# A change to a kernel

A Trainium2 kernel in Tile. Each change is traced through the code before it is run; then its result is given, and at the end why.

## The reference

~~~python
import numpy as np
def setup_inputs():
    batch, c, h, w = (16, 64, 64, 64)
    window_size = 8
    stride = 4
    return {'x': np.random.randn(batch, c, h, w).astype(np.float32), 'window_size': window_size, 'stride': stride}
def reference(x: np.ndarray, window_size: int, stride: int) -> np.ndarray:
    batch, c, h, w = x.shape
    n_h = (h - window_size) // stride + 1
    n_w = (w - window_size) // stride + 1
    result = np.zeros((batch, n_h, n_w, c, window_size, window_size), dtype=np.float32)
    for i in range(n_h):
        for j in range(n_w):
            h_start = i * stride
            w_start = j * stride
            result[:, i, j] = x[:, :, h_start:h_start + window_size, w_start:w_start + window_size].copy()
    return result
import numpy as _np_drawn
_drawn = setup_inputs
def setup_inputs():
    _np_drawn.random.seed(192896458)
    return _drawn()
~~~

## The kernel

This version passes the check below.

~~~python
from contextlib import ExitStack
import concourse.bass as bass
import concourse.tile as tile
from concourse import bass_utils, mybir
from concourse._compat import with_exitstack
@with_exitstack
def kernel_body(
    ctx: ExitStack,
    tc: tile.TileContext,
    x: bass.AP,
    window_size: int,
    stride: int,
    out: bass.AP,
):
    nc = tc.nc
    P = nc.NUM_PARTITIONS
    B, C, H, W = x.shape
    Bo, NH, NW, Co, WSo, WSo2 = out.shape
    WS = int(window_size)
    ST = int(stride)
    assert Bo == B and Co == C and WSo == WS and WSo2 == WS
    f32 = mybir.dt.float32
    CHI = P // B
    CLO = C // CHI
    assert CHI * B == P and CLO * CHI == C
    lpool = ctx.enter_context(tc.tile_pool(name="lpool", bufs=1))
    gpool = ctx.enter_context(tc.tile_pool(name="gpool", bufs=28))
    L = lpool.tile([P, CLO, H, W], f32)
    HHALF = H // 2
    x_v = x.rearrange("b (ch cl) h w -> b ch cl h w", ch=CHI)
    nc.scalar.dma_start(out=L[:, :, 0:HHALF, :], in_=x_v[:, :, :, 0:HHALF, :])
    nc.scalar.dma_start(out=L[:, :, HHALF:H, :], in_=x_v[:, :, :, HHALF:H, :])
    for i in range(NH):
        for j in range(NW):
            g = gpool.tile([P, CLO, WS, WS], f32, name="g")
            src = L[:, :, i * ST : i * ST + WS, j * ST : j * ST + WS]
            nc.vector.tensor_copy(out=g[:, :, :, :], in_=src)
            nc.sync.dma_start(out=out[:, i, j, :, :, :], in_=g[:, :, :, :])
_INS = ['x', 'window_size', 'stride']
_OUTS = [((16, 15, 15, 64, 8, 8), 'float32')]
_NUMBERS = {'window_size': 8, 'stride': 4}
def kernel(**inputs):
    import numpy as _np
    import concourse.bacc as _bacc
    import concourse.tile as _tile
    from concourse import mybir as _mybir
    from concourse.bass_utils import run_bass_kernel_spmd as _run
    nc = _bacc.Bacc("TRN2", target_bir_lowering=False, num_devices=1)
    arrays, args = {}, []
    for name in _INS:
        if name in _NUMBERS:
            args.append(_NUMBERS[name])
            continue
        a = _np.ascontiguousarray(inputs[name])
        if a.dtype.kind in "iu":
            a = a.astype(_np.int64)
        arrays[f"in_{name}_dram"] = a
        args.append(nc.dram_tensor(f"in_{name}_dram", a.shape, _mybir.dt.from_np(a.dtype), kind="ExternalInput").ap())
    for i, (shape, dtype) in enumerate(_OUTS):
        dt = _mybir.dt.from_np(_np.dtype(dtype))
        args.append(nc.dram_tensor(f"out_{i}_dram", shape, dt, kind="ExternalOutput").ap())
    with _tile.TileContext(nc) as tc:
        kernel_body(tc, *args)
    r = _run(nc, [arrays], core_ids=[0])
    got = tuple(r.results[0][f"out_{i}_dram"] for i in range(len(_OUTS)))
    return got[0]
~~~

## The check

Each version is built for the chip and then run in the instruction-level simulator with its race detector on. The run must end, and the outputs must be finite and agree with the reference within bounds. A version can fail by a data race, a semaphore race, a deadlock, NaN or inf, wrong values, a read of memory that it has not written, or a refusal by the build. The simulator fills memory that was never written with NaN and refuses most reads of bytes that still belong to an earlier tile. Tile gives a tile its slot at its first write; tiles of one tag take their slots in the order in which the code first writes them, while other ready work may be reordered; a deadlock over slots is found when the kernel is built.

## Change 1, to the kernel above

~~~diff
--- before.py
+++ after.py
@@ -20,22 +20,123 @@
     ST = int(stride)
     assert Bo == B and Co == C and WSo == WS and WSo2 == WS
     f32 = mybir.dt.float32
-    CHI = P // B
-    CLO = C // CHI
-    assert CHI * B == P and CLO * CHI == C
+    i32 = mybir.dt.int32
+    ALU = mybir.AluOpType
+    CH = 2
+    HQ = P // (B * CH)
+    CL = C // CH
+    RB = H // HQ
+    NSLOT = RB // ST
+    NWIN = NH * NW
+    CFREE = C * WS * WS
+    HP = P // CH
+    YB = 8
+    NY = B // YB
+    QP = YB * HQ
+    assert HQ == 4 and WS == 2 * ST and QP == 32 and NSLOT == 4
     lpool = ctx.enter_context(tc.tile_pool(name="lpool", bufs=1))
-    gpool = ctx.enter_context(tc.tile_pool(name="gpool", bufs=28))
-    L = lpool.tile([P, CLO, H, W], f32)
-    HHALF = H // 2
-    x_v = x.rearrange("b (ch cl) h w -> b ch cl h w", ch=CHI)
-    nc.scalar.dma_start(out=L[:, :, 0:HHALF, :], in_=x_v[:, :, :, 0:HHALF, :])
-    nc.scalar.dma_start(out=L[:, :, HHALF:H, :], in_=x_v[:, :, :, HHALF:H, :])
-    for i in range(NH):
-        for j in range(NW):
-            g = gpool.tile([P, CLO, WS, WS], f32, name="g")
-            src = L[:, :, i * ST : i * ST + WS, j * ST : j * ST + WS]
-            nc.vector.tensor_copy(out=g[:, :, :, :], in_=src)
-            nc.sync.dma_start(out=out[:, i, j, :, :, :], in_=g[:, :, :, :])
+    ipool = ctx.enter_context(tc.tile_pool(name="ipool", bufs=1))
+    gpool = ctx.enter_context(tc.tile_pool(name="gpool", bufs=1))
+    L = lpool.tile([P, CL, RB, W], f32)
+    x_v = x.rearrange("(y b) (ch cl) (hq r) w -> ch y hq b cl (r w)", y=NY, ch=CH, hq=HQ)
+    SMALL = 4
+    def load(eng, ch, y, q, c0, c1):
+        p0 = ch * HP + y * QP + q
+        eng.dma_start(out=L[p0 : p0 + QP - HQ + 1 : HQ, c0:c1, :, :], in_=x_v[ch, y, q, :, c0:c1, :])
+    for y in range(NY):
+        for q in range(HQ):
+            load(nc.sync, 0, y, q, SMALL, CL)
+            load(nc.gpsimd, 0, y, q, 0, SMALL)
+            load(nc.gpsimd, 1, y, q, 0, CL)
+    def itile(name):
+        return ipool.tile([P, 1], i32, name=name)
+    pi, tb, tq, tc_, th, idx, idx_y0, idx_y1, idx_lo, idx_hi = (
+        itile(n) for n in ("pi", "tb", "tq", "tc", "th", "idx", "idx_y0", "idx_y1", "idx_lo", "idx_hi")
+    )
+    FAR = float(2 * B * NWIN)
+    nc.gpsimd.iota(pi[:, :], pattern=[[0, 1]], base=0, channel_multiplier=1)
+    def bits(d, shift, mask):
+        nc.vector.tensor_scalar(out=d[:, :], in0=pi[:, :], scalar1=shift, scalar2=mask, op0=ALU.logical_shift_right, op1=ALU.bitwise_and)
+    def mul(d, a, m):
+        nc.vector.tensor_scalar(out=d[:, :], in0=a[:, :], scalar1=float(m), scalar2=None, op0=ALU.mult)
+    def tt(d, a, b, op):
+        nc.vector.tensor_tensor(out=d[:, :], in0=a[:, :], in1=b[:, :], op=op)
+    bits(tb, 2, B - 1)
+    bits(tq, 0, HQ - 1)
+    bits(tc_, 6, 1)
+    mul(tb, tb, NWIN)
+    mul(th, tq, NSLOT * NW)
+    tt(tb, tb, th, ALU.add)
+    mul(th, tc_, NW)
+    tt(idx, tb, th, ALU.add)
+    bits(th, 5, 1)
+    mul(th, th, FAR)
+    tt(idx_y0, idx, th, ALU.add)
+    nc.vector.tensor_scalar(out=th[:, :], in0=th[:, :], scalar1=-1.0, scalar2=FAR, op0=ALU.mult, op1=ALU.add)
+    tt(idx_y1, idx, th, ALU.add)
+    nc.vector.tensor_scalar(out=tq[:, :], in0=tq[:, :], scalar1=float(HQ - 1), scalar2=FAR, op0=ALU.is_equal, op1=ALU.mult)
+    tt(th, tc_, tq, ALU.mult)
+    tt(idx_hi, idx, th, ALU.add)
+    nc.vector.tensor_scalar(out=tc_[:, :], in0=tc_[:, :], scalar1=-1.0, scalar2=1.0, op0=ALU.mult, op1=ALU.add)
+    tt(th, tc_, tq, ALU.mult)
+    tt(idx_lo, tb, th, ALU.add)
+    mul(th, tc_, NW)
+    tt(idx_lo, idx_lo, th, ALU.add)
+    o_v = out.rearrange("b i j c r w -> (b i j) (c r w)")
+    nxt = [min(p + 1, 31) for p in range(32)]
+    NG = 4
+    G = [gpool.tile([P, C, WS, WS], f32, name=f"G{n}") for n in range(NG)]
+    def scatter(g, ix, j, s):
+        st = nc.gpsimd.indirect_dma_start(
+            out=o_v,
+            out_offset=bass.IndirectOffsetOnAxis(ap=ix[:, 0:1], axis=0),
+            in_=g.rearrange("p c r w -> p (c r w)"),
+            in_offset=None,
+            element_offset=(s * NW + j) * CFREE,
+            bounds_check=B * NWIN - 1,
+            oob_is_err=False,
+        )
+        tc.declare_no_dep(st.ins, group="stores", reason="each store writes rows of its own")
+        tc.add_to_no_dep_group("stores", st.ins)
+    def fill(g, half, s, j, lo, n, copies):
+        d = slice(half * HP + lo, half * HP + lo + n)
+        cols = slice(j * ST, j * ST + WS)
+        for ch in (half, 1 - half):
+            f = slice(ch * HP + lo, ch * HP + lo + n)
+            cs = slice(ch * CL, (ch + 1) * CL)
+            copy = copies[ch != half]
+            if s < NSLOT - 1:
+                copy(out=g[d, cs, :, :], in_=L[f, :, s * ST : s * ST + WS, cols])
+            else:
+                copy(out=g[d, cs, 0:ST, :], in_=L[f, :, s * ST : RB, cols])
+                nc.vector.stream_shuffle(out=g[d, cs, ST:WS, :], in_=L[f, :, 0:ST, cols], mask=nxt)
+    act, dve = nc.scalar.copy, nc.vector.tensor_copy
+    EARLY = 3
+    assert EARLY < NG
+    for t in range(NG):
+        for half in range(CH):
+            p0 = half * HP + (QP if t < EARLY else 0)
+            nc.vector.memset(G[t][p0 : p0 + QP, :, :, :], 0.0)
+    t = 0
+    for y in range(NY):
+        for j in range(EARLY):
+            for half in range(CH):
+                fill(G[t % NG], half, half, j, y * QP, QP, (act, dve))
+            scatter(G[t % NG], (idx_y0, idx_y1)[y], j, 0)
+            t += 1
+    units = [(j, s) for j in range(NW) for s in (0, 2) if s or j >= EARLY]
+    for j, s in units:
+        g = G[t % NG]
+        t += 1
+        if s == 0:
+            for half in range(CH):
+                fill(g, half, s + half, j, 0, HP, (act, dve))
+            scatter(g, idx, j, s)
+        else:
+            turn = j % 2
+            fill(g, turn, s, j, 0, HP, (act, act))
+            fill(g, 1 - turn, s + 1, j, 0, HP, (dve, dve))
+            scatter(g, (idx_hi, idx_lo)[turn], j, s)
 _INS = ['x', 'window_size', 'stride']
 _OUTS = [((16, 15, 15, 64, 8, 8), 'float32')]
 _NUMBERS = {'window_size': 8, 'stride': 4}
~~~

### Trace

1. The diff is one hunk. It replaces the layout and the loop.
- Constants: CH=2, HQ=4, CL=32, RB=16, NSLOT=4, NWIN=225, CFREE=4096, HP=64, NY=2, QP=32.
- `L` becomes [128,32,16,64] fp32. It is loaded by 24 DMAs with a partition step of 4.
- Ten [128,1] int32 index tiles are built by `iota` and VectorE ops.
- Four `G` tiles of [128,64,8,8] are filled by ScalarE copies, VectorE copies and `stream_shuffle`.
- Stores become indirect scatters on GpSimd in a no-dependency group, with `bounds_check=3599`.
- No PSUM and no explicit semaphores are used.

2. Space. `L` takes 32·16·64·4 = 131072 B. Four `G` tiles take 4·16384 = 65536 B, and the index tiles are small even padded. The total is about 193 KiB against about 208 KiB usable, so it fits.

Slots. Each `G` has its own name `G{n}`, and each index tile has its own `name`. If the tag follows the name, as it does for the default tag, each tile has one slot and `bufs=1` causes no wait.

3. Loads. Partition p = ch·64 + y·32 + 4b' + q.
- The slice `p0 : p0+29 : 4` has 8 partitions and matches the 8 values of b in `x_v[ch,y,q]`.
- ch 0 is covered by c 4:32 (sync) and c 0:4 (gpsimd). ch 1 is covered by c 0:32.
- Over y and q every partition and channel is written.
- The partition step is in dim 0. The Trainium skill, "DMA: Bandwidth & Descriptors", warns of partition steps in non-leading dims, which is not this case. It does not state whether a dim-0 step of 4 is accepted, so a build risk remains.
- Descriptor counts are 8×32 runs of 4096 B per DMA, which is small.

4. Indices.
- `tb` = (p>>2)&15 = y·8+b' = b, `tq` = q, `tc_` = p>>6 = half.
- `idx` = 225b + 60q + 15·half.
- The scatter adds `element_offset` = (15s+j) rows, so the row is 225b + 15(4q+half+s) + j, which is window i = 4q+s+half.
- All values stay below 2^24, so the fp32 ALU is exact: the maximum is about 3570+7200.
- Every tile is written before it is read: `pi` by iota, `th` by `mul`, and the rest by `bits` or `tt`.

5. Masked indices.
- `th` = bit 5 · 7200, so `idx_y0` pushes the y=1 partitions out of range and `idx_y1` pushes the y=0 partitions out.
- `tq` becomes 7200 where q==3. `idx_hi` = `idx` + half·`tq`, which drops q=3 in half 1. That is window i = 12+2+1 = 15, which does not exist since NH=15.
- `tc_` becomes 1−half. `idx_lo` = `tb` + (1−half)·`tq` + 15(1−half), where `tb` already holds 225b+60q. Half 0 therefore carries slot s+1 and drops q=3, and half 1 carries slot s.
- With turn=0, `fill(g,0,s)` and `fill(g,1,s+1)` pair with `idx_hi`. With turn=1, `fill(g,1,s)` and `fill(g,0,s+1)` pair with `idx_lo`. Both pairings agree.

6. Can the offset carry a valid index past the bound, or a masked index back inside it?
- Largest valid row, s=2: b=15, q=3, slot 2, j=14 gives 3375+180+30+14 = 3599, equal to the bound.
- For s=0: 3375+180+15+14 = 3584.
- Masked indices are at least 7200, so they are out of range whether or not the check includes the offset.

7. Fill values.
- For destination half h, the loop takes ch=h (same partitions) and ch=1−h (source shifted by 64). It writes channels ch·32 onward from `L[f]`, where f has the same b and q. All 64 channels are written.
- For slot s<3, rows 4s..4s+8 stay within 16 (s=2 gives 8:16).
- For slot 3, rows 12:16 are copied, and the lower four rows come from rows 0:4 of partition p+1, which is q+1 of the same b when q<3.
- When q=3, the shuffle brings another batch's data or a clamped partition 31. This is finite, written data in a dropped row.
- `nxt` has 32 entries and the operand has 64 partitions. The result is right if the mask applies to each group of 32.

8. Operand legality.
- The start partitions are 0, 32, 64 and 96.
- Copies with shifted partitions have one input, so the two-input quadrant hazard in the Trainium skill, "VectorE: DVE Perf Modes", does not arise. The `tt` inputs all start at partition 0.
- In the s=2 units, `(act, act)` puts a 64-partition shifted copy on ScalarE, and `stream_shuffle` with ch≠half moves 64 partitions from 64:128 to 0:64 or the reverse.
- The Trainium skill, "GPSIMD Engine Reference", says free any-quadrant routing needs at most 32 active partitions. A half-to-half move of 64 is a narrower routing, and whether it is allowed is not stated. This stays a build risk and is not a shown fault.
- The access patterns have three free dims (32, 8 or 4, 8).

9. Unwritten reads. A scatter reads all 128 partitions of `g`.
- Memsets: G0..G2 get 32:64 and 96:128. G3 gets 0:32 and 64:96.
- t=0,1,2 (y=0) use G0..G2. They fill 0:32 and 64:96, and the memset covers the other quadrants.
- t=3 (y=1, j=0) uses G3. It fills 32:64 and 96:128, and the memset covers 0:32 and 64:96.
- t=4,5 use G0 and G1, which are already fully written.
- From t=6 (G2, unit (0,2)) each fill writes both halves whole, so no scatter reads an unwritten byte.

10. Coverage and races on DRAM.
- The early trips write s=0 for j=0..2, with b 0–7 and b 8–15 separately.
- `units` holds (j,2) for all j and (j,0) for j≥3, which is 27 units, the last being (14,2) at t=32 on G0.
- Windows i = 4q+{0,1} and 4q+{2,3} cover 0..14 once per b and j.
- In-range indices are unique within each DMA, and the rows are disjoint between DMAs, so the no-dependency declaration among stores matches the addresses written.

11. Reuse of `G`. Does `declare_no_dep` also drop the scatter's read of `g` against the next fill?
- The call names the group "stores", and only scatters are added to it. The fills and index ops are outside the group.
- The RAW edge fill→scatter and the WAR edge scatter t→fill t+4 therefore remain tracked on the tile.
- Two scatters on one `G` only read it, with a fill ordered between them.
- ScalarE and VectorE write disjoint channel ranges or row ranges of `g`.
- The memsets are earlier writes to the same tiles and are tracked.

12. Weighing. Index arithmetic, coverage and initialisation all close by numbers, and no fault is certain. The riskiest access is the refill of `G[t % NG]` after an in-flight scatter. It is closed by the group holding only the stores: `tc.add_to_no_dep_group("stores", st.ins)`. The remaining risks are a refusal of the 64-partition shifted shuffle or the stepped-partition DMA, and a race detector treating each indirect store as touching all of `o_v`. The forecast is a pass.

Verdict before the run: it passes the check (chance of passing: 66 in 100).

### Result

The version passed the check. It also gave the right result on a Trainium2 chip.

## Why change 1 passed

A near version read memory that it had not written, or went out of bounds:

~~~text
RuntimeError: Attempt to read data for sbuf tensor G0_121 (id: 17) accessed memory that's partially uninitialized
~~~

From that version to this one:

~~~diff
--- before.py
+++ after.py
@@ -112,13 +112,21 @@
                 nc.vector.stream_shuffle(out=g[d, cs, ST:WS, :], in_=L[f, :, 0:ST, cols], mask=nxt)
     act, dve = nc.scalar.copy, nc.vector.tensor_copy
-    EARLY = 4
+    EARLY = 3
+    assert EARLY < NG
+    for t in range(NG):
+        for half in range(CH):
+            p0 = half * HP + (QP if t < EARLY else 0)
+            nc.vector.memset(G[t][p0 : p0 + QP, :, :, :], 0.0)
+    t = 0
     for y in range(NY):
         for j in range(EARLY):
             for half in range(CH):
-                fill(G[j % NG], half, half, j, y * QP, QP, (act, dve))
-            scatter(G[j % NG], (idx_y0, idx_y1)[y], j, 0)
+                fill(G[t % NG], half, half, j, y * QP, QP, (act, dve))
+            scatter(G[t % NG], (idx_y0, idx_y1)[y], j, 0)
+            t += 1
     units = [(j, s) for j in range(NW) for s in (0, 2) if s or j >= EARLY]
-    for n, (j, s) in enumerate(units):
-        g = G[(EARLY + n) % NG]
+    for j, s in units:
+        g = G[t % NG]
+        t += 1
         if s == 0:
             for half in range(CH):
~~~

The easiest place to break is the early scatters. `in_=g.rearrange("p c r w -> p (c r w)")` reads all 128 partitions of `g`, while `fill(..., y * QP, QP, ...)` writes 32 partitions per half: 0:32 and 64:96 for y=0. The index tiles drop the other rows at the destination, but the source pattern still names them. The deciding rule comes from the check and the message: an indirect scatter's read of never-written SBUF bytes fails.

The near version has no memset. Its first scatter (y=0, j=0) reads `G[0]` with 32:64 and 96:128 unwritten, which is the read behind "G0_121 ... partially uninitialized": the message names the tile, only scatters read it, and by the next scatter on `G[0]` (y=1, j=0) all four quadrants are filled.

Here `nc.vector.memset(G[t][p0 : p0 + QP, :, :, :], 0.0)` zeroes the quadrants each tile's first fill skips. With `EARLY = 3` and the counter `t`, G0 to G2 are first filled with y=0 (memset 32:64, 96:128) and G3 at t=3 with y=1 (memset 0:32, 64:96). The test `t < EARLY` in the memset makes that pairing; it would hold without `assert EARLY < NG` too, since with a larger `EARLY` every tile is first filled with y=0 and gets the matching memset.

In the near version those rows carry indices of at least 7200 against `bounds_check` 3599, so the output on a chip would likely be unaffected; not run.

The trace in hindsight. The forecast was right. Step 9 decided it, pairing each memset with the quadrants the first fill leaves out. Step 4's figure holds: 3375+180+15 = 3570, and no index tile exceeds 10770. Step 3 is loose in "8×32 runs of 4096 B per DMA": that is the ch 1 loads, while the ch 0 loads have 8×28 and 8×4 runs. Step 11 is false in "disjoint channel ranges or row ranges": ScalarE and VectorE split channels in the s=0 trips, but in the s=2 units they write different partition halves, and the row split of slot 3 lies within VectorE; the writes are disjoint all the same. Steps 2 and 11 rested on unprinted builder behaviour (tags from `name`, the scope of `declare_no_dep`), and step 7 on the mask acting per 32 partitions. The pass and the right chip result settle the stepped-partition load, the shifted 64-partition copies and shuffle, the mask, and the detector's view of `o_v`.

To carry over. When an indirect scatter drops rows by out-of-range indices, its SBUF source pattern still spans those partitions; for each buffer's first use, check that every partition in the source is written by a fill or a memset, following the buffer rotation trip by trip.
